# A change to a kernel

A Trainium2 kernel in Tile. Each change is traced through the code before it is run; then its result is given, and at the end why.

## The reference

~~~python
import math
import jax, jax.numpy as jnp
from jax import lax
import numpy as np
D_MODEL = 2048
BATCH = 1
SEQ = 256
DEPTH = 1
D_RNN = 2048
RNN_BLOCKS = 16
RNN_BLOCK_W = D_RNN // RNN_BLOCKS
CONV_W = 4
LRU_C = 8.0
HEAD_DIM = 128
HEADS_PER_GROUP = 8
DILATED_GROUPS = ((128, 1), (512, 4), (2048, 16))
N_GROUPS = len(DILATED_GROUPS)
N_ATTN_HEADS = N_GROUPS * HEADS_PER_GROUP
D_QKV = N_ATTN_HEADS * HEAD_DIM
D_ATTN_OUT = HEADS_PER_GROUP * HEAD_DIM
ATTN_BLOCK = 128
ROPE_THETA = 500000.0
ROT_DIM = HEAD_DIM // 4
NORM_EPS = 1e-6
SPLIT_SIZES = (D_RNN, D_RNN, D_QKV, D_QKV, D_QKV, D_ATTN_OUT, D_MODEL, D_MODEL)
D_IN_TOTAL = 2 * D_RNN + 3 * D_QKV + D_ATTN_OUT + 2 * D_MODEL
kernel_name = "hybrid_rglru_dilated_attn_block"
def rms_norm(x, g):
    xf = x.astype(jnp.float32)
    y = xf * lax.rsqrt(jnp.mean(xf * xf, axis=-1, keepdims=True) + NORM_EPS)
    return (y * g.astype(jnp.float32)).astype(x.dtype)
def split_columns(p):
    offs, acc = [], 0
    for s in SPLIT_SIZES[:-1]:
        acc += s
        offs.append(acc)
    return jnp.split(p, offs, axis=-1)
def partial_rope(t, pos):
    half = ROT_DIM // 2
    inv = jnp.exp(-math.log(ROPE_THETA) * jnp.arange(half, dtype=jnp.float32) * (2.0 / ROT_DIM))
    ang = pos.astype(jnp.float32)[:, None] * inv[None, :]
    cos = jnp.cos(ang)[None, :, None, :]
    sin = jnp.sin(ang)[None, :, None, :]
    tr = t[..., :ROT_DIM].astype(jnp.float32)
    t1, t2 = tr[..., :half], tr[..., half:]
    rot = jnp.concatenate([t1 * cos - t2 * sin, t2 * cos + t1 * sin], axis=-1)
    return jnp.concatenate([rot.astype(t.dtype), t[..., ROT_DIM:]], axis=-1)
def rg_lru(u, conv_w, conv_b, w_rg, b_rg, w_ig, b_ig, lru_lambda):
    B, S, C = u.shape
    xc = lax.conv_general_dilated(
        u, conv_w[:, None, :].astype(u.dtype), window_strides=(1,), padding=[(CONV_W - 1, 0)],
        dimension_numbers=("NWC", "WIO", "NWC"), feature_group_count=C) + conv_b
    xb = xc.reshape(B, S, RNN_BLOCKS, RNN_BLOCK_W)
    r = jax.nn.sigmoid(jnp.einsum('bsnc,ncd->bsnd', xb, w_rg).reshape(B, S, C) + b_rg)
    i = jax.nn.sigmoid(jnp.einsum('bsnc,ncd->bsnd', xb, w_ig).reshape(B, S, C) + b_ig)
    log_a = -LRU_C * r.astype(jnp.float32) * jax.nn.softplus(-lru_lambda.astype(jnp.float32))
    a = jnp.exp(log_a)
    b = jnp.sqrt(-jnp.expm1(2.0 * log_a)) * (i * xc).astype(jnp.float32)
    def combine(left, right):
        a1, b1 = left
        a2, b2 = right
        return a1 * a2, a2 * b1 + b2
    _, h = lax.associative_scan(combine, (a, b), axis=1)
    return h.astype(u.dtype)
def dilated_group_attention(q, k, v, window, dilation):
    B, S, H, D = q.shape
    L = S // dilation
    steps = window // dilation
    n_blk = -(-L // ATTN_BLOCK)
    Lp = n_blk * ATTN_BLOCK
    def to_blocks(t):
        t = t.reshape(B, L, dilation, H, D).transpose(0, 2, 1, 3, 4)
        t = jnp.pad(t, ((0, 0), (0, 0), (0, Lp - L), (0, 0), (0, 0)))
        return t.reshape(B, dilation, n_blk, ATTN_BLOCK, H, D)
    def with_prev(t):
        prev = jnp.pad(t, ((0, 0), (0, 0), (1, 0), (0, 0), (0, 0), (0, 0)))[:, :, :-1]
        return jnp.concatenate([prev, t], axis=3)
    qb = to_blocks(q).astype(jnp.float32)
    kk = with_prev(to_blocks(k)).astype(jnp.float32)
    vv = with_prev(to_blocks(v)).astype(jnp.float32)
    s = jnp.einsum('brnqhd,brnkhd->brnhqk', qb, kk) * (D ** -0.5)
    qi = jnp.arange(ATTN_BLOCK)[:, None]
    kj = jnp.arange(2 * ATTN_BLOCK)[None, :]
    dist = qi + ATTN_BLOCK - kj
    key_pos = jnp.arange(n_blk)[:, None, None] * ATTN_BLOCK + kj[None] - ATTN_BLOCK
    valid = (dist >= 0)[None] & (dist <= steps)[None] & (key_pos >= 0)
    s = jnp.where(valid[None, None, :, None], s, -1e30)
    m = jnp.max(s, axis=-1)
    p = jnp.exp(s - m[..., None])
    l = jnp.sum(p, axis=-1)
    o = jnp.einsum('brnhqk,brnkhd->brnqhd', p, vv) / jnp.swapaxes(l, -1, -2)[..., None]
    log_den = jnp.swapaxes(m + jnp.log(l), -1, -2)
    def from_blocks(t):
        rest = t.shape[4:]
        t = t.reshape((B, dilation, Lp) + rest)[:, :, :L]
        t = jnp.moveaxis(t, 1, 2)
        return t.reshape((B, S) + rest)
    return from_blocks(o), from_blocks(log_den)
def setup_inputs(seed: int = 0) -> dict:
    key = jax.random.key(seed)
    ks = jax.random.split(key, 16)
    f32 = jnp.float32
    nrm = lambda k, shape, scale: jax.random.normal(k, shape, f32) * scale
    u = jax.random.uniform(ks[8], (DEPTH, D_RNN), f32, 0.9, 0.999)
    s = u ** (1.0 / LRU_C)
    lru_lambda = jnp.log(s) - jnp.log1p(-s)
    return {
        "x": jax.random.normal(ks[0], (BATCH, SEQ, D_MODEL), f32),
        "ln_pre_g": 1.0 + nrm(ks[1], (DEPTH, D_MODEL), 0.02),
        "w_in": nrm(ks[2], (DEPTH, D_MODEL, D_IN_TOTAL), D_MODEL ** -0.5),
        "conv_w": nrm(ks[3], (DEPTH, CONV_W, D_RNN), CONV_W ** -0.5),
        "conv_b": nrm(ks[4], (DEPTH, D_RNN), 0.02),
        "w_rg": nrm(ks[5], (DEPTH, RNN_BLOCKS, RNN_BLOCK_W, RNN_BLOCK_W), RNN_BLOCK_W ** -0.5),
        "b_rg": nrm(ks[6], (DEPTH, D_RNN), 0.02),
        "w_ig": nrm(ks[7], (DEPTH, RNN_BLOCKS, RNN_BLOCK_W, RNN_BLOCK_W), RNN_BLOCK_W ** -0.5),
        "b_ig": nrm(ks[9], (DEPTH, D_RNN), 0.02),
        "lru_lambda": lru_lambda,
        "w_rnn_out": nrm(ks[10], (DEPTH, D_RNN, D_MODEL), D_RNN ** -0.5),
        "w_attn_out": nrm(ks[11], (DEPTH, D_ATTN_OUT, D_MODEL), D_ATTN_OUT ** -0.5),
        "w_o": nrm(ks[12], (DEPTH, D_MODEL, D_MODEL), D_MODEL ** -0.5),
        "ln_post_g": 1.0 + nrm(ks[13], (DEPTH, D_MODEL), 0.02),
    }
def reference(x, ln_pre_g, w_in, conv_w, conv_b, w_rg, b_rg, w_ig, b_ig, lru_lambda,
              w_rnn_out, w_attn_out, w_o, ln_post_g):
    B, S, _ = x.shape
    pos = jnp.arange(S)
    for layer in range(DEPTH):
        h = rms_norm(x, ln_pre_g[layer])
        proj = jnp.einsum('bsd,de->bse', h, w_in[layer])
        rnn_x, rnn_gate, q, k, v, attn_gate, g_rnn, g_attn = split_columns(proj)
        hr = rg_lru(rnn_x, conv_w[layer], conv_b[layer], w_rg[layer], b_rg[layer],
                    w_ig[layer], b_ig[layer], lru_lambda[layer])
        y_rnn = jnp.einsum('bsc,cd->bsd', hr * jax.nn.silu(rnn_gate), w_rnn_out[layer])
        q = partial_rope(q.reshape(B, S, N_ATTN_HEADS, HEAD_DIM), pos)
        k = partial_rope(k.reshape(B, S, N_ATTN_HEADS, HEAD_DIM), pos)
        v = v.reshape(B, S, N_ATTN_HEADS, HEAD_DIM)
        q = q.reshape(B, S, N_GROUPS, HEADS_PER_GROUP, HEAD_DIM)
        k = k.reshape(B, S, N_GROUPS, HEADS_PER_GROUP, HEAD_DIM)
        v = v.reshape(B, S, N_GROUPS, HEADS_PER_GROUP, HEAD_DIM)
        outs, dens = [], []
        for g, (window, dilation) in enumerate(DILATED_GROUPS):
            o_g, d_g = dilated_group_attention(q[:, :, g], k[:, :, g], v[:, :, g], window, dilation)
            outs.append(o_g)
            dens.append(d_g)
        alpha = jax.nn.softmax(jnp.stack(dens, axis=0), axis=0)
        o = jnp.sum(alpha[..., None] * jnp.stack(outs, axis=0), axis=0)
        o = o.reshape(B, S, D_ATTN_OUT).astype(x.dtype)
        y_attn = jnp.einsum('bsc,cd->bsd', o * jax.nn.silu(attn_gate), w_attn_out[layer])
        merged = jax.nn.sigmoid(g_rnn) * y_rnn + jax.nn.sigmoid(g_attn) * y_attn
        y = jnp.einsum('bsd,de->bse', merged, w_o[layer])
        x = x + rms_norm(y, ln_post_g[layer])
    return x
_drawn_inputs = setup_inputs
def setup_inputs(seed=0):
    import zlib
    import numpy as np
    out = dict(_drawn_inputs(seed))
    spreads = {}
    factors = {'b_rg': 8.0, 'b_ig': 8.0, 'ln_post_g': 3.925}
    for name, (base, spread) in spreads.items():
        noise = np.random.default_rng([zlib.crc32(name.encode()), seed]).standard_normal(out[name].shape)
        drawn = base * np.exp(spread * noise) if base else spread * noise
        out[name] = __import__('jax').numpy.asarray(drawn.astype(out[name].dtype))
    for name, factor in factors.items():
        out[name] = (out[name] * factor).astype(out[name].dtype)
    return out
~~~

## The kernel

This version passes the check below.

~~~python
import math
from contextlib import ExitStack
import concourse.bass as bass
import concourse.tile as tile
from concourse import mybir
from concourse._compat import with_exitstack
F32 = mybir.dt.float32
F32R = mybir.dt.float32r
AF = mybir.ActivationFunctionType
ALU = mybir.AluOpType
AX = mybir.AxisListType
P = 128
D = 2048
S = 256
NK = D // P
GRP = 512
HD = 128
NH = 8
NG = 3
ROT = 32
EPS = 1e-6
SCALE = HD ** -0.5
OFF_RX = 0
OFF_RG = 2048
OFF_Q = 4096
OFF_K = OFF_Q + 3072
OFF_V = OFF_K + 3072
OFF_AG = OFF_V + 3072
OFF_GR = OFF_AG + 1024
OFF_GA = OFF_GR + 2048
CW, CB, BR, BI, LAM, GP = 0, 4, 5, 6, 7, 8
NPAR = 9
WARM = 15
AHEAD = 3
@with_exitstack
def hybrid_block(ctx: ExitStack, tc: tile.TileContext, x, xt, par, g_post, w_in, w_rg, w_ig,
                 w_rnn_out, w_attn_out, w_o, masks, trig, out):
    nc = tc.nc
    ctx.enter_context(tc.manual_schedule(engines={mybir.EngineType.SP, mybir.EngineType.PE, mybir.EngineType.Activation, mybir.EngineType.DVE,
                                          mybir.EngineType.Pool}))
    const = ctx.enter_context(tc.tile_pool(name="const", bufs=1))
    big = ctx.enter_context(tc.tile_pool(name="big", bufs=1))
    raw = ctx.enter_context(tc.tile_pool(name="raw", bufs=3))
    spl = ctx.enter_context(tc.tile_pool(name="spl", bufs=4))
    work = ctx.enter_context(tc.tile_pool(name="work", bufs=2))
    ps_acc = ctx.enter_context(tc.tile_pool(name="ps_acc", bufs=2, space=bass.MemoryType.PSUM))
    ps_aux = ctx.enter_context(tc.tile_pool(name="ps_aux", bufs=4, space=bass.MemoryType.PSUM))
    NBIG = 28
    def bigt(name, dt=F32):
        return big.tile([P, 1024], dt, name=name, tag="big", bufs=NBIG)
    def split(src, name, eng=None):
        h, l = bigt(f"{name}h", F32R), bigt(f"{name}l", F32R)
        nc.scalar.activation(h, src, AF.Copy)
        (eng or nc.vector).tensor_tensor(l, src, h.bitcast(F32), op=ALU.subtract)
        return h, l
    def turn(dst, srcs, name):
        tr = work.tile([P, 2, 4, P], F32, name=f"tr{name}", tag="turn")
        for t in range(2):
            nc.vector.transpose(tr[:, t].rearrange("p e n -> p (e n)"), srcs[t])
        d4 = dst.rearrange("p (t b n) -> p t b n", t=2, b=4)
        for b in range(4):
            yield 1.0
            for e in range(4):
                nc.sync.dma_start(d4[e * 32:(e + 1) * 32, :, b, :], tr[b * 32:(b + 1) * 32, :, e, :])
    def split_turned(t, name):
        h, l = bigt(f"{name}h", F32R), bigt(f"{name}l", F32R)
        src, h4, l4 = (a.rearrange(f"p ({o}) -> p u c i", u=8, c=4, i=32)
                       for a, o in ((t, "u c i"), (h, "c u i"), (l, "c u i")))
        nc.scalar.activation(h4, src, AF.Copy)
        nc.vector.tensor_tensor(l4, src, h4.bitcast(F32), op=ALU.subtract)
        return h, l
    jobs = []
    now = [0]
    def tick():
        now[0] += 1
        heavy = True
        for job in list(jobs):
            if job[0] <= now[0] and (heavy or job[2]):
                heavy = heavy and job[2]
                step(job)
    def step(job):
        try:
            d = next(job[1])
            job[2] = isinstance(d, float)
            job[0] = now[0] + int(d)
        except StopIteration:
            jobs.remove(job)
    def spawn(gen):
        job = [now[0], gen, False]
        jobs.append(job)
        step(job)
    def finish_jobs():
        while jobs:
            tick()
    ones = const.tile([P, P], F32, name="ones")
    nc.gpsimd.memset(ones, 1.0)
    warm = ps_aux.tile([P, GRP], F32, name="warm", tag="aux")
    for _ in range(WARM):
        nc.tensor.matmul(warm[:, 0:P], ones, ones, start=True, stop=True)
    par_sb = const.tile([P, NPAR, NK], F32, name="par_sb")
    xh, xl = [], []
    sq = [bigt("sq0"), bigt("sq1")]
    nc.sync.dma_start(par_sb, par)
    def load_x(q, n):
        t, h, l = bigt(f"xr{q}"), bigt(f"xh{q}", F32R), bigt(f"xl{q}", F32R)
        for k0 in range(0, 4, n):
            r0 = q * 512 + k0 * P
            nc.sync.dma_start(t[:, k0 * S:(k0 + n) * S].rearrange("p (k n) -> p k n", n=S),
                              xt[r0:r0 + n * P, :].rearrange("(k p) n -> p k n", p=P))
            yield
        for k in range(4):
            s = slice(k * S, (k + 1) * S)
            gk = par_sb[:, GP, q * 4 + k:q * 4 + k + 1]
            nc.scalar.activation(h[:, s], t[:, s], AF.Copy, scale=gk)
            nc.vector.scalar_tensor_tensor(l[:, s], t[:, s], gk, h[:, s].bitcast(F32), op0=ALU.mult, op1=ALU.subtract)
            xh.append(h[:, s])
            xl.append(l[:, s])
            if k == 3:
                nc.gpsimd.tensor_tensor(sq[min(q, 1)], t, t, op=ALU.mult)
                if q:
                    nc.gpsimd.tensor_tensor(sq[0], sq[0], sq[1], op=ALU.add)
            if (k + 1) % n == 0 or n == 4:
                yield
    plan = []
    for half in range(2):
        for g in range(NG):
            c0 = g * 1024 + half * GRP
            plan += [(w_in, OFF_Q + c0, NK, f"q{g}{half}"), (w_in, OFF_K + c0, NK, f"k{g}{half}")]
        plan += [(w_in, OFF_V + g * 1024 + half * GRP, NK, f"v{g}{half}") for g in range(NG)]
        plan.append((w_in, OFF_AG + half * GRP, NK, f"ag{half}"))
    plan += [(w_in, OFF_GA + j * GRP, NK, f"ga{j}") for j in range(4)]
    for j in range(4):
        plan += [(w_in, OFF_RX + j * GRP, NK, f"rx{j}"), (w_in, OFF_RG + j * GRP, NK, f"rg{j}")]
        if j < 2:
            plan += [(w_attn_out, jj * GRP, 8, f"ao{jj}") for jj in (2 * j, 2 * j + 1)]
        elif j == 2:
            plan.append((w_in, OFF_GR, NK, "gr0"))
    plan += [(w_in, OFF_GR + j * GRP, NK, f"gr{j}") for j in range(1, 4)]
    plan += [(w_rnn_out, j * GRP, NK, f"ro{j}") for j in range(4)]
    plan += [(w_o, j * GRP, range(3), f"o{j}") for j in range(2)] + [(w_o, j * GRP, [3], f"o{j}") for j in range(2)]
    plan += [(w_o, j * GRP, NK, f"o{j}") for j in range(2, 4)]
    def raw_stream():
        first = True
        for w, col0, nk, tag in plan:
            for kq in range(nk // 4) if isinstance(nk, int) else nk:
                t = raw.tile([P, 4, GRP], F32, name=f"raw_{tag}_{kq}", tag="raw")
                n = 4 if not first else 1 if kq == 0 else 2
                xs = load_x(kq, n) if first else iter(())
                for k0 in range(0, 4, n):
                    next(xs, None)
                    r0 = (kq * 4 + k0) * P
                    nc.sync.dma_start(t[:, k0:k0 + n, :], w[r0:r0 + n * P, col0:col0 + GRP]
                                      .rearrange("(k p) n -> p k n", p=P))
                yield tag, kq * 4, n, t, xs
            first = False
    def weight_stream():
        raws, queue = raw_stream(), []
        while True:
            while len(queue) < 3:
                r = next(raws, None)
                if r is None:
                    break
                queue.append(r)
            if not queue:
                return
            tag, kk0, n, t, xs = queue[0]
            for k in range(0, 4, 2):
                h = spl.tile([P, 2, GRP], F32R, name=f"wh_{tag}_{kk0 + k}", tag="wh")
                l = spl.tile([P, 2, GRP], F32R, name=f"wl_{tag}_{kk0 + k}", tag="wl")
                m = min(n, 2)
                for i in range(0, 2, m):
                    next(xs, None)
                    src = t[:, k + i:k + i + m, :]
                    nc.scalar.activation(h[:, i:i + m, :], src, AF.Copy)
                    nc.vector.tensor_tensor(l[:, i:i + m, :], src, h[:, i:i + m, :].bitcast(F32), op=ALU.subtract)
                if k == 2:
                    queue.pop(0)
                    for r in raws:
                        queue.append(r)
                        break
                yield tag, kk0 + k, [(h[:, kk, :], l[:, kk, :]) for kk in range(2)]
    stream = weight_stream()
    ready = []
    def next_pair(tag):
        while len(ready) <= AHEAD:
            p = next(stream, None)
            if p is None:
                break
            ready.append(p)
        p = ready.pop(0)
        assert p[0] == tag
        return p[1], p[2]
    def mm_tok(acc, t, k, lh, ll, wh, wl, nk):
        ts = slice(t * P, (t + 1) * P)
        acc = acc[t] if isinstance(acc, list) else acc[:, t, :]
        nc.tensor.matmul(acc, lh[k][:, ts], wh, start=(k == 0), stop=False)
        nc.tensor.matmul(acc, lh[k][:, ts], wl, start=False, stop=False)
        nc.tensor.matmul(acc, ll[k][:, ts], wh, start=False, stop=(k == nk - 1))
    def proj_tok(lh, ll, nk, tag, acc=None, steps=None):
        if acc is None:
            acc = ps_acc.tile([P, 2, GRP], F32, name=f"acc_{tag}", tag="acc")
        for _ in range(steps or nk // 2):
            k0, pair = next_pair(tag)
            for kk, (wh, wl) in enumerate(pair):
                for t in range(2):
                    mm_tok(acc, t, k0 + kk, lh, ll, wh, wl, nk)
            tick()
        return acc
    def proj_chan(tag):
        acc = ps_acc.tile([P, 4, S], F32, name=f"acc_{tag}", tag="acc")
        for _ in range(NK // 2):
            k0, pair = next_pair(tag)
            for kk, (wh, wl) in enumerate(pair):
                k = k0 + kk
                for c in range(4):
                    cs = slice(c * P, (c + 1) * P)
                    nc.tensor.matmul(acc[:, c, :], wh[:, cs], xh[k], start=(k == 0 and c % 2 == 0),
                                     stop=False, skip_group_check=True)
                    nc.tensor.matmul(acc[:, c, :], wh[:, cs], xl[k], start=False, stop=False,
                                     skip_group_check=True)
                    nc.tensor.matmul(acc[:, c, :], wl[:, cs], xh[k], start=False, stop=(k == NK - 1),
                                     skip_group_check=True)
            tick()
        return acc
    mask_sb = const.tile([P, 2, GRP], F32, name="mask_sb")
    trig_sb = const.tile([P, 2, 2, ROT], F32, name="trig_sb")
    rstd = const.tile([P, 2], F32, name="rstd")
    rstd_bc = const.tile([P, S], F32, name="rstd_bc")
    def norm_stats(kind, acc):
        s = sq[0]
        nc.gpsimd.tensor_tensor(s[:, 0:512], s[:, 0:512], s[:, 512:1024], op=ALU.add)
        nc.gpsimd.tensor_tensor(s[:, 0:256], s[:, 0:256], s[:, 256:512], op=ALU.add)
        yield 5
        pb = ps_aux.tile([P, 512], F32, name="pb", tag="aux")
        nc.tensor.matmul(pb[:, 0:S], ones, s[:, 0:S], start=True, stop=True)
        for t in range(2):
            nc.tensor.matmul(pb[:, S + t:S + t + 1], s[:, t * P:(t + 1) * P], ones[:, 0:1], start=False, stop=True,
                             skip_group_check=True)
        for dst, src in ((rstd_bc, pb[:, 0:S]), (rstd, pb[:, S:S + 2])):
            nc.vector.tensor_scalar(dst, src, 1.0 / D, EPS, op0=ALU.mult, op1=ALU.add)
        for dst in (rstd_bc, rstd):
            nc.scalar.activation(dst, dst, AF.Sqrt)
            nc.vector.reciprocal(dst, dst)
        yield 1
        yield from qk_group(kind, 0, 0, acc)
    sp = const.tile([P, 4, NK], F32, name="sp")
    def softplus():
        lam = par_sb[:, LAM, :]
        e, z, z2, acc = (sp[:, i, :] for i in range(4))
        yield 3
        nc.vector.tensor_scalar(z, lam, -1.0, None, op0=ALU.mult)
        nc.vector.tensor_tensor(z, z, lam, op=ALU.max)
        nc.scalar.activation(e, z, AF.Exp, scale=-1.0)
        yield 1
        nc.vector.tensor_scalar(z, e, 2.0, None, op0=ALU.add)
        nc.vector.reciprocal(z, z)
        nc.vector.tensor_tensor(z, z, e, op=ALU.mult)
        nc.vector.tensor_tensor(z2, z, z, op=ALU.mult)
        nc.vector.tensor_scalar(acc, z2, 1.0 / 19, 1.0 / 17, op0=ALU.mult, op1=ALU.add)
        for n in (15, 13, 11, 9, 7, 5, 3, 1):
            nc.vector.tensor_tensor(acc, acc, z2, op=ALU.mult)
            nc.vector.tensor_scalar(acc, acc, 1.0 / n, None, op0=ALU.add)
            if n % 4 == 3:
                yield 2
        nc.vector.tensor_tensor(acc, acc, z, op=ALU.mult)
        nc.vector.tensor_scalar(e, lam, -1.0, 0.0, op0=ALU.mult, op1=ALU.max)
        nc.vector.scalar_tensor_tensor(e, acc, 2.0, e, op0=ALU.mult, op1=ALU.add)
        nc.vector.tensor_scalar(e, e, -8.0, None, op0=ALU.mult)
    def natural(ap):
        return ap.rearrange("p (l q r) -> p r q l", l=16, q=4, r=4)
    def classes(ap):
        return ap.rearrange("p (r q l) -> p r q l", l=16, q=4, r=4)
    hsv = {}
    def load_gates(j):
        gw = bigt(f"gw{j}")
        for i, w in enumerate((w_rg, w_ig)):
            nc.sync.dma_start(gw[:, i * 512:(i + 1) * 512].rearrange("p (n d) -> p n d", d=P),
                              w[j * 4:j * 4 + 4].rearrange("n c d -> c n d"))
        return gw
    def rnn_front(j, acc, gw, nsp):
        u, xc = bigt(f"u{j}"), bigt(f"xc{j}")
        for c in range(4):
            cs = slice(c * S, (c + 1) * S)
            nc.vector.tensor_tensor(natural(u[:, cs]), classes(acc[:, c, :]), classes(rstd_bc), op=ALU.mult)
        gwh, gwl = split(gw, f"gw{j}", nc.gpsimd)
        for c in range(4):
            yield 1
            n, c0 = j * 4 + c, c * S
            def pp(i):
                return par_sb[:, i, n:n + 1]
            nc.gpsimd.tensor_scalar(xc[:, c0:c0 + S], u[:, c0:c0 + S], pp(CW + 3), pp(CB), op0=ALU.mult, op1=ALU.add)
            for back in (1, 2, 3):
                nc.vector.scalar_tensor_tensor(xc[:, c0 + back:c0 + S], u[:, c0:c0 + S - back], pp(CW + 3 - back),
                                               xc[:, c0 + back:c0 + S], op0=ALU.mult, op1=ALU.add)
        yield 1
        xch, xcl = split(xc, f"xc{j}")
        yield 2
        rt, it = bigt(f"rt{j}"), bigt(f"it{j}")
        for c in range(4):
            if c:
                yield 1
            n = j * 4 + c
            cs = slice(c * S, (c + 1) * S)
            pg = ps_aux.tile([P, 2, S], F32, name=f"pg{n}", tag="aux")
            for i in range(2):
                ws = slice((i * 4 + c) * P, (i * 4 + c + 1) * P)
                nc.tensor.matmul(pg[:, i, :], gwh[:, ws], xch[:, cs], start=(i == 0), stop=False, skip_group_check=True)
                nc.tensor.matmul(pg[:, i, :], gwh[:, ws], xcl[:, cs], start=False, stop=False, skip_group_check=True)
                nc.tensor.matmul(pg[:, i, :], gwl[:, ws], xch[:, cs], start=False, stop=True, skip_group_check=True)
            nc.scalar.activation(rt[:, cs], pg[:, 0, :], AF.Sigmoid, bias=par_sb[:, BR, n:n + 1])
            nc.scalar.activation(it[:, cs], pg[:, 1, :], AF.Sigmoid, bias=par_sb[:, BI, n:n + 1])
        nc.gpsimd.tensor_tensor(it, it, xc, op=ALU.mult)
        yield 1
        a, th = bigt(f"a{j}"), bigt(f"th{j}")
        for c in range(4):
            if c == 2:
                yield 2
            n = j * 4 + c
            cs = slice(c * S, (c + 1) * S)
            nc.scalar.activation(a[:, cs], rt[:, cs], AF.Exp, scale=nsp[:, n:n + 1])
            nc.scalar.activation(th[:, cs], rt[:, cs], AF.Tanh, scale=nsp[:, n:n + 1])
        nc.gpsimd.tensor_tensor(rt, a, a, op=ALU.mult)
        yield 2
        nc.vector.scalar_tensor_tensor(th, rt, 1.0, th, op0=ALU.add, op1=ALU.mult)
        yield 1
        nc.scalar.activation(th, th, AF.Sqrt, scale=-1.0)
        yield 2
        nc.vector.tensor_tensor(it, it, th, op=ALU.mult)
        yield 1
        h = bigt(f"h{j}")
        hsv[j] = h
        for c in range(4):
            cs = slice(c * S, (c + 1) * S)
            nc.vector.tensor_tensor_scan(h[:, cs], a[:, cs], it[:, cs], 0.0, ALU.mult, ALU.add)
    rnn_h, rnn_l = {}, {}
    def rnn_back(j, acc):
        z = bigt(f"z{j}")
        z4 = z.rearrange("p (c n) -> p c n", n=S)
        nc.vector.tensor_tensor(z4, acc, rstd_bc.unsqueeze(1).to_broadcast([P, 4, S]), op=ALU.mult)
        sg = bigt(f"sg{j}")
        nc.scalar.activation(sg, z, AF.Sigmoid)
        nc.gpsimd.tensor_tensor(z, z, sg, op=ALU.mult)
        yield 2
        while j not in hsv:
            yield 1
        yield 1
        for c in range(4):
            cs = slice(c * S, (c + 1) * S)
            nc.vector.tensor_tensor(classes(z[:, cs]), classes(z[:, cs]), natural(hsv[j][:, cs]), op=ALU.mult)
        yield 1
        h, l = split(z, f"rn{j}", nc.gpsimd)
        for c in range(4):
            rnn_h[j * 4 + c] = h[:, c * S:(c + 1) * S]
            rnn_l[j * 4 + c] = l[:, c * S:(c + 1) * S]
    qkv = {}
    def qk_group(kind, g, half, acc):
        tr = bigt(f"{kind}T{g}{half}")
        hf = ROT // 2
        rs = []
        for t in range(2):
            if t:
                yield 1
            r = work.tile([P, 4, 4, 32], F32, name=f"{kind}r{g}{half}{t}", tag="rope")
            nc.scalar.activation(r.rearrange("p e h j -> p h e j"), acc[:, t, :].rearrange("p (h e j) -> p h e j", h=4, e=4),
                                 AF.Copy, scale=rstd[:, t:t + 1])
            m = work.tile([P, 2, 4, ROT], F32, name=f"{kind}m{g}{half}{t}", tag="ropem")
            rot = r[:, 0]
            cosb = trig_sb[:, t, 0, :].unsqueeze(1).to_broadcast([P, 4, ROT])
            nc.vector.tensor_tensor(m[:, 0], rot, cosb, op=ALU.mult)
            for o in range(2):
                sn = trig_sb[:, t, 1, o * hf:(o + 1) * hf].unsqueeze(1).to_broadcast([P, 4, hf])
                nc.vector.tensor_tensor(m[:, 1, :, o * hf:(o + 1) * hf], rot[:, :, (1 - o) * hf:(2 - o) * hf], sn,
                                        op=ALU.mult)
            nc.vector.tensor_tensor(rot, m[:, 0], m[:, 1], op=ALU.add)
            rs.append(r.rearrange("p e h j -> p (e h j)"))
        yield from turn(tr, rs, f"{kind}{g}{half}")
        yield 3
        if g == 0:
            qkv[kind, g, half] = tuple(a.rearrange("p (c n) -> p c n", c=4) for a in split_turned(tr, f"{kind}s{half}"))
        elif kind == "q":
            q = bigt(f"qc{g}{half}")
            nc.gpsimd.tensor_copy(q.rearrange("p (h u i) -> p u h i", h=4, u=8), tr.rearrange("p (u h i) -> p u h i", u=8, h=4))
            qkv[kind, g, half] = q.rearrange("p (h n) -> p h n", h=4)
        else:
            qkv[kind, g, half] = tr.rearrange("p (t b h i) -> p t b h i", t=2, b=4, h=4)
    def v_group(g, half, acc):
        v = bigt(f"v{g}{half}")
        v4 = v.rearrange("p (t h d) -> p t h d", t=2, d=HD)
        for t in range(2):
            nc.scalar.activation(v4[:, t].rearrange("p h d -> p (h d)"), acc[:, t, :], AF.Copy,
                                 scale=rstd[:, t:t + 1])
        qkv["v", g, half] = v4
    sgate = {}
    def attn_gate(half, acc):
        z = bigt(f"agz{half}")
        sg = bigt(f"ags{half}")
        z3, s3 = (a.rearrange("p (t n) -> p t n", n=GRP) for a in (z, sg))
        for t in range(2):
            nc.scalar.activation(z3[:, t], acc[:, t, :], AF.Copy, scale=rstd[:, t:t + 1])
            nc.scalar.activation(s3[:, t], acc[:, t, :], AF.Sigmoid, scale=rstd[:, t:t + 1])
        nc.vector.tensor_tensor(z, z, sg, op=ALU.mult)
        sgate[half] = z3
    prob, rden = {}, {}
    def scores(half, hh):
        h = half * 4 + hh
        rden[h] = const.tile([P, 2, 4], F32, name=f"rd{h}")
        (qh, ql), (kh, kl) = qkv["q", 0, half], qkv["k", 0, half]
        exs = []
        for t in range(2):
            if t:
                yield 1
            ts = slice(t * P, (t + 1) * P)
            st = rden[h][:, t]
            ss = ps_aux.tile([P, GRP], F32, name=f"ss{h}{t}", tag="aux")
            nc.tensor.matmul(ss[:, :S], qh[:, hh, ts], kh[:, hh, :], start=True, stop=False)
            nc.tensor.matmul(ss[:, :S], qh[:, hh, ts], kl[:, hh, :], start=False, stop=False)
            nc.tensor.matmul(ss[:, :S], ql[:, hh, ts], kh[:, hh, :], start=False, stop=True)
            for g in (1, 2):
                nc.tensor.matmul(ss[:, (g + 1) * P:(g + 2) * P], qkv["q", g, half][:, hh, ts],
                                 qkv["k", g, half][:, t, :, hh, :], start=True, stop=True)
            sm = work.tile([P, GRP], F32, name=f"sm{h}{t}", tag="sm")
            nc.vector.tensor_tensor_reduce(out=sm, in0=ss, in1=mask_sb[:, t], scale=1.0, scalar=-3e38, op0=ALU.add,
                                           op1=ALU.max, accum_out=st[:, 0:1])
            nc.vector.tensor_scalar(st[:, 1:2], st[:, 0:1], -SCALE, None, op0=ALU.mult)
            ex = work.tile([P, GRP], F32, name=f"ex{h}{t}", tag="ex")
            nc.scalar.activation(ex.rearrange("p (e c j) -> p c e j", e=4, c=4),
                                 sm.rearrange("p (c e j) -> p c e j", c=4, e=4),
                                 AF.Exp, bias=st[:, 1:2], scale=SCALE, accum_out=st[:, 2:3])
            exs.append(ex)
        yield 1
        nc.vector.reciprocal(rden[h][:, :, 3:4], rden[h][:, :, 2:3])
        pt = bigt(f"pt{h}")
        yield from turn(pt, exs, f"p{h}")
        yield 3
        prob[h] = bigt(f"pr{h}").rearrange("p (t c n) -> p t c n", t=2, c=4)
        for t in range(2):
            nc.gpsimd.tensor_copy(prob[h][:, t].rearrange("p c (b i) -> p b c i", b=4),
                                  pt[:, t * GRP:(t + 1) * GRP].rearrange("p (b c i) -> p b c i", b=4, c=4))
    aoh, aol = {}, {}
    og = {}
    def weighted(half, hh):
        h = half * 4 + hh
        if hh == 0:
            og[half] = [work.tile([P, 4, 4, 32], F32, name=f"og{half}{t}", tag="og") for t in range(2)]
        oo = ps_aux.tile([P, GRP], F32, name=f"oo{h}", tag="aux")
        for t in range(2):
            ts = slice(t * P, (t + 1) * P)
            for c, (g, kt) in enumerate(((0, 0), (0, 1), (1, t), (2, t))):
                nc.tensor.matmul(oo[:, ts], prob[h][:, t, c, :], qkv["v", g, half][:, kt, hh, :],
                                 start=(c == 0 and t == 0), stop=(c == 3), skip_group_check=True)
        for t in range(2):
            ts = slice(t * P, (t + 1) * P)
            nc.vector.scalar_tensor_tensor(og[half][t][:, :, hh, :], oo[:, ts].rearrange("p (e j) -> p e j", e=4),
                                           rden[h][:, t, 3:4],
                                           sgate[half][:, t, hh * HD:(hh + 1) * HD].rearrange("p (e j) -> p e j", e=4),
                                           op0=ALU.mult, op1=ALU.mult)
        if hh == 3:
            yield 1
            ot = bigt(f"ot{half}")
            yield from turn(ot, [o.rearrange("p e h j -> p (e h j)") for o in og[half]], f"o{half}")
            yield 3
            h, l = split_turned(ot, f"at{half}")
            for c in range(4):
                aoh[half * 4 + c], aol[half * 4 + c] = (a[:, c * S:(c + 1) * S] for a in (h, l))
    def after(n, gen):
        yield n
        yield from gen
    for half in range(2):
        for g in range(NG):
            if half == 0 and g == 0:
                spawn(norm_stats("q", proj_tok(xh, xl, NK, "q00")))
                nc.sync.dma_start(trig_sb, trig)
                nc.sync.dma_start(mask_sb, masks)
                spawn(qk_group("k", g, half, proj_tok(xh, xl, NK, "k00")))
            else:
                spawn(qk_group("q", g, half, proj_tok(xh, xl, NK, f"q{g}{half}")))
                spawn(qk_group("k", g, half, proj_tok(xh, xl, NK, f"k{g}{half}")))
        for hh in range(4):
            spawn(after(9, scores(half, hh)))
        for g in range(NG):
            v_group(g, half, proj_tok(xh, xl, NK, f"v{g}{half}"))
        attn_gate(half, proj_tok(xh, xl, NK, f"ag{half}"))
        for hh in range(4):
            spawn(after(2, weighted(half, hh)))
    def gate(j, nm):
        acc = proj_tok(xh, xl, NK, f"{nm}{j}")
        s = bigt(f"{nm}{j}").rearrange("p (t n) -> p t n", n=GRP)
        for t in range(2):
            nc.scalar.activation(s[:, t], acc[:, t, :], AF.Sigmoid, scale=rstd[:, t:t + 1])
        return s
    nsp = sp[:, 0, :]
    spawn(after(2, softplus()))
    ya = [gate(j, "ga") for j in range(4)]
    finish_jobs()
    def y_attn(j):
        acc = proj_tok(aoh, aol, 8, f"ao{j}")
        for t in range(2):
            nc.vector.tensor_tensor(ya[j][:, t], acc[:, t, :], ya[j][:, t], op=ALU.mult)
    gr = []
    for j in range(4):
        gw = load_gates(j)
        spawn(rnn_front(j, proj_chan(f"rx{j}"), gw, nsp))
        spawn(rnn_back(j, proj_chan(f"rg{j}")))
        if j < 2:
            y_attn(2 * j)
            y_attn(2 * j + 1)
        elif j == 2:
            gr.append(gate(0, "gr"))
    for j in range(1, 4):
        gr.append(gate(j, "gr"))
    finish_jobs()
    mh, ml = {}, {}
    def merge(j, acc):
        m3, mt, ms = gr[j], bigt(f"mt{j}"), []
        for t in range(2):
            if t:
                yield 1
            nc.vector.tensor_tensor(m3[:, t], acc[:, t, :], m3[:, t], op=ALU.mult)
            m = work.tile([P, GRP], F32, name=f"m{j}{t}", tag="ex")
            nc.vector.tensor_tensor(m.rearrange("p (e c j) -> p c e j", e=4, c=4), *(
                a[:, t].rearrange("p (c e j) -> p c e j", c=4, e=4) for a in (m3, ya[j])), op=ALU.add)
            ms.append(m)
        yield from turn(mt, ms, f"m{j}")
        yield 3
        h, l = split_turned(mt, f"m{j}")
        for c in range(4):
            mh[j * 4 + c], ml[j * 4 + c] = (a[:, c * S:(c + 1) * S] for a in (h, l))
    gp = [bigt(f"gp{i}") for i in range(2)]
    xres = [[bigt(f"xres{t}{i}") for i in range(2)] for t in range(2)]
    def load_last():
        for i in range(2):
            nc.sync.dma_start(gp[i], g_post[i * 1024:(i + 1) * 1024].partition_broadcast(P))
            yield 5
        for t in range(2):
            for i in range(2):
                nc.sync.dma_start(xres[t][i], x[t * P:(t + 1) * P, i * 1024:(i + 1) * 1024])
                yield 4
    for j in range(4):
        spawn(merge(j, proj_tok(rnn_h, rnn_l, NK, f"ro{j}")))
    spawn(after(2, load_last()))
    y = [[bigt(f"y{t}{i}") for i in range(2)] for t in range(2)]
    fin = const.tile([P, 2, 8], F32, name="fin")
    eps = const.tile([P, 1], F32, name="eps")
    nc.gpsimd.memset(eps, EPS)
    def square(j, t, acc):
        s2 = work.tile([P, GRP], F32, name=f"sq{j}{t}", tag="sm")
        nc.scalar.activation(s2, acc, AF.Square, accum_out=fin[:, t, j:j + 1])
    def gain(j, t, acc):
        cs = slice((j % 2) * GRP, (j % 2 + 1) * GRP)
        nc.vector.tensor_tensor(y[t][j // 2][:, cs], acc, gp[j // 2][:, cs], op=ALU.mult)
    def last(t, acc):
        f = fin[:, t]
        square(3, t, acc)
        nc.vector.tensor_scalar(f[:, 5:6], f[:, 3:4], f[:, 4:5], 1.0 / D, op0=ALU.add, op1=ALU.mult)
        nc.scalar.activation(f[:, 6:7], f[:, 5:6], AF.Sqrt, bias=eps)
        gain(3, t, acc)
        nc.vector.reciprocal(f[:, 7:8], f[:, 6:7])
        for j in (1, 0, 2, 3):
            cs = slice((j % 2) * GRP, (j % 2 + 1) * GRP)
            yj, xj = y[t][j // 2][:, cs], xres[t][j // 2][:, cs]
            if j == 0:
                nc.scalar.activation(yj, yj, AF.Copy, scale=f[:, 7:8])
                nc.gpsimd.tensor_tensor(yj, yj, xj, op=ALU.add)
            else:
                nc.vector.scalar_tensor_tensor(yj, yj, f[:, 7:8], xj, op0=ALU.mult, op1=ALU.add)
        for j in (1, 2, 0, 3):
            cs = slice((j % 2) * GRP, (j % 2 + 1) * GRP)
            nc.sync.dma_start(out[t * P:(t + 1) * P, j * GRP:(j + 1) * GRP], y[t][j // 2][:, cs])
    accs = [proj_tok(mh, ml, NK, f"o{j}", steps=6) for j in range(2)]
    for j in range(3):
        acc = proj_tok(mh, ml, NK, f"o{j}", *((accs[j], 2) if j < 2 else ()))
        for t in range(2):
            square(j, t, acc[:, t, :])
            gain(j, t, acc[:, t, :])
    finish_jobs()
    for t in range(2):
        nc.vector.tensor_reduce(fin[:, t, 4:5], fin[:, t, 0:3], axis=AX.X, op=ALU.add)
    acc = [ps_aux.tile([P, GRP], F32, name=f"acc_o3{t}", tag="aux") for t in range(2)]
    held = []
    for i in range(NK // 2):
        k0, pair = next_pair("o3")
        if i < NK // 4:
            for kk, (wh, wl) in enumerate(pair):
                for t in range(2):
                    mm_tok(acc, t, k0 + kk, mh, ml, wh, wl, NK)
        else:
            held.append((k0, pair))
    for t in range(2):
        for k0, pair in held:
            for kk, (wh, wl) in enumerate(pair):
                mm_tok(acc, t, k0 + kk, mh, ml, wh, wl, NK)
        last(t, acc[t])
_INS = ["x", "xt", "par", "g_post", "w_in", "w_rg", "w_ig", "w_rnn_out", "w_attn_out", "w_o", "masks", "trig"]
def _constants():
    import numpy as np
    n = np.arange(S)
    tok = (n // 64) + 4 * ((n % 64) // 16) + 16 * (n % 16)
    masks = np.full((2, P, GRP), -1e30, np.float32)
    for t in range(2):
        q = tok[t * P:(t + 1) * P][:, None]
        own = tok[t * P:(t + 1) * P][None, :]
        d0 = q - tok[None, :]
        d1 = q - own
        masks[t, :, :S][(d0 >= 0) & (d0 <= 128)] = 0.0
        masks[t, :, S:S + P][(d1 >= 0) & (d1 % 4 == 0) & (d1 <= 512)] = 0.0
        masks[t, :, S + P:][(d1 >= 0) & (d1 % 16 == 0) & (d1 <= 2048)] = 0.0
    half = ROT // 2
    inv = np.exp(np.float32(-math.log(500000.0)) * np.arange(half, dtype=np.float32) * np.float32(2.0 / ROT))
    ang = tok.astype(np.float32)[:, None] * inv[None, :].astype(np.float32)
    cos, sin = np.cos(ang), np.sin(ang)
    trig = np.stack([np.concatenate([cos, cos], 1), np.concatenate([-sin, sin], 1)], 1).astype(np.float32)
    trig = trig.reshape(2, P, 2, ROT).transpose(1, 0, 2, 3)
    return np.ascontiguousarray(masks.transpose(1, 0, 2)), np.ascontiguousarray(trig)
def kernel(x, ln_pre_g, w_in, conv_w, conv_b, w_rg, b_rg, w_ig, b_ig, lru_lambda,
           w_rnn_out, w_attn_out, w_o, ln_post_g):
    import numpy as np
    import concourse.bacc as bacc
    from concourse.bass_utils import run_bass_kernel_spmd as run
    x = np.asarray(x)
    xp = np.ascontiguousarray(x[0].reshape(16, 4, 4, D).transpose(2, 1, 0, 3).reshape(S, D))
    rows = [np.asarray(conv_w)[0], np.asarray(conv_b), np.asarray(b_rg), np.asarray(b_ig),
            np.asarray(lru_lambda), np.asarray(ln_pre_g)]
    par = np.concatenate(rows, 0).reshape(NPAR, NK, P).transpose(2, 0, 1)
    masks, trig = _constants()
    given = {
        "x": xp, "xt": xp.T, "par": par, "g_post": np.asarray(ln_post_g)[0], "w_in": np.asarray(w_in)[0],
        "w_rg": np.asarray(w_rg)[0], "w_ig": np.asarray(w_ig)[0], "w_rnn_out": np.asarray(w_rnn_out)[0],
        "w_attn_out": np.asarray(w_attn_out)[0], "w_o": np.asarray(w_o)[0], "masks": masks, "trig": trig,
    }
    nc = bacc.Bacc("TRN2", target_bir_lowering=False, num_devices=1)
    arrays, args = {}, []
    for name in _INS:
        a = np.ascontiguousarray(given[name])
        arrays[f"in_{name}_dram"] = a
        args.append(nc.dram_tensor(f"in_{name}_dram", a.shape, mybir.dt.from_np(a.dtype), kind="ExternalInput").ap())
    args.append(nc.dram_tensor("out_0_dram", (S, D), F32, kind="ExternalOutput").ap())
    with tile.TileContext(nc, schedule_with_timeline_sim=True) as tc:
        hybrid_block(tc, *args)
    r = run(nc, [arrays], core_ids=[0])
    got = r.results[0]["out_0_dram"]
    return np.ascontiguousarray(got.reshape(4, 4, 16, D).transpose(2, 1, 0, 3)).reshape(1, S, D)
~~~

## The check

Each version is built for the chip and then run in the instruction-level simulator with its race detector on. The run must end, and the outputs must be finite and agree with the reference within bounds. A version can fail by a data race, a semaphore race, a deadlock, NaN or inf, wrong values, a read of memory that it has not written, or a refusal by the build. The simulator fills memory that was never written with NaN and refuses most reads of bytes that still belong to an earlier tile. Tile gives a tile its slot at its first write; tiles of one tag take their slots in the order in which the code first writes them, while other ready work may be reordered; a deadlock over slots is found when the kernel is built.

## Change 1, to the kernel above

~~~diff
--- before.py
+++ after.py
@@ -30,7 +30,7 @@
 OFF_GA = OFF_GR + 2048
 CW, CB, BR, BI, LAM, GP = 0, 4, 5, 6, 7, 8
 NPAR = 9
-WARM = 15
+WARM = 9
 AHEAD = 3
 @with_exitstack
 def hybrid_block(ctx: ExitStack, tc: tile.TileContext, x, xt, par, g_post, w_in, w_rg, w_ig,
@@ -94,15 +94,18 @@
             tick()
     ones = const.tile([P, P], F32, name="ones")
     nc.gpsimd.memset(ones, 1.0)
+    first = const.tile([P, 1], F32, name="first")
+    nc.scalar.activation(first, ones[:, 0:1], AF.Copy)
     warm = ps_aux.tile([P, GRP], F32, name="warm", tag="aux")
     for _ in range(WARM):
         nc.tensor.matmul(warm[:, 0:P], ones, ones, start=True, stop=True)
     par_sb = const.tile([P, NPAR, NK], F32, name="par_sb")
     xh, xl = [], []
     sq = [bigt("sq0"), bigt("sq1")]
-    nc.sync.dma_start(par_sb, par)
     def load_x(q, n):
         t, h, l = bigt(f"xr{q}"), bigt(f"xh{q}", F32R), bigt(f"xl{q}", F32R)
+        if q == 0:
+            nc.sync.dma_start(par_sb, par)
         for k0 in range(0, 4, n):
             r0 = q * 512 + k0 * P
             nc.sync.dma_start(t[:, k0 * S:(k0 + n) * S].rearrange("p (k n) -> p k n", n=S),
@@ -147,10 +150,13 @@
                 n = 4 if not first else 1 if kq == 0 else 2
                 xs = load_x(kq, n) if first else iter(())
                 for k0 in range(0, 4, n):
-                    next(xs, None)
+                    if n > 1:
+                        next(xs, None)
                     r0 = (kq * 4 + k0) * P
                     nc.sync.dma_start(t[:, k0:k0 + n, :], w[r0:r0 + n * P, col0:col0 + GRP]
                                       .rearrange("(k p) n -> p k n", p=P))
+                    if n == 1:
+                        next(xs)
                 yield tag, kq * 4, n, t, xs
             first = False
     def weight_stream():
@@ -169,10 +175,13 @@
                 l = spl.tile([P, 2, GRP], F32R, name=f"wl_{tag}_{kk0 + k}", tag="wl")
                 m = min(n, 2)
                 for i in range(0, 2, m):
-                    next(xs, None)
+                    if m == 2:
+                        next(xs, None)
                     src = t[:, k + i:k + i + m, :]
                     nc.scalar.activation(h[:, i:i + m, :], src, AF.Copy)
                     nc.vector.tensor_tensor(l[:, i:i + m, :], src, h[:, i:i + m, :].bitcast(F32), op=ALU.subtract)
+                    if m == 1:
+                        next(xs)
                 if k == 2:
                     queue.pop(0)
                     for r in raws:
@@ -374,7 +383,7 @@
             nc.vector.tensor_tensor(rot, m[:, 0], m[:, 1], op=ALU.add)
             rs.append(r.rearrange("p e h j -> p (e h j)"))
         yield from turn(tr, rs, f"{kind}{g}{half}")
-        yield 3
+        yield 5
         if g == 0:
             qkv[kind, g, half] = tuple(a.rearrange("p (c n) -> p c n", c=4) for a in split_turned(tr, f"{kind}s{half}"))
         elif kind == "q":
@@ -403,6 +412,8 @@
     prob, rden = {}, {}
     def scores(half, hh):
         h = half * 4 + hh
+        while ("k", 2, half) not in qkv or ("q", 2, half) not in qkv:
+            yield 1
         rden[h] = const.tile([P, 2, 4], F32, name=f"rd{h}")
         (qh, ql), (kh, kl) = qkv["q", 0, half], qkv["k", 0, half]
         exs = []
@@ -476,7 +487,7 @@
                 spawn(qk_group("q", g, half, proj_tok(xh, xl, NK, f"q{g}{half}")))
                 spawn(qk_group("k", g, half, proj_tok(xh, xl, NK, f"k{g}{half}")))
         for hh in range(4):
-            spawn(after(9, scores(half, hh)))
+            spawn(after(3, scores(half, hh)))
         for g in range(NG):
             v_group(g, half, proj_tok(xh, xl, NK, f"v{g}{half}"))
         attn_gate(half, proj_tok(xh, xl, NK, f"ag{half}"))
@@ -540,8 +551,6 @@
     spawn(after(2, load_last()))
     y = [[bigt(f"y{t}{i}") for i in range(2)] for t in range(2)]
     fin = const.tile([P, 2, 8], F32, name="fin")
-    eps = const.tile([P, 1], F32, name="eps")
-    nc.gpsimd.memset(eps, EPS)
     def square(j, t, acc):
         s2 = work.tile([P, GRP], F32, name=f"sq{j}{t}", tag="sm")
         nc.scalar.activation(s2, acc, AF.Square, accum_out=fin[:, t, j:j + 1])
@@ -551,21 +560,22 @@
     def last(t, acc):
         f = fin[:, t]
         square(3, t, acc)
-        nc.vector.tensor_scalar(f[:, 5:6], f[:, 3:4], f[:, 4:5], 1.0 / D, op0=ALU.add, op1=ALU.mult)
-        nc.scalar.activation(f[:, 6:7], f[:, 5:6], AF.Sqrt, bias=eps)
-        gain(3, t, acc)
-        nc.vector.reciprocal(f[:, 7:8], f[:, 6:7])
-        for j in (1, 0, 2, 3):
-            cs = slice((j % 2) * GRP, (j % 2 + 1) * GRP)
+        nc.scalar.activation(f[:, 5:6], f[:, 3:4], AF.Sqrt, bias=f[:, 4:5], scale=1.0 / D)
+        nc.vector.reciprocal(f[:, 6:7], f[:, 5:6])
+        hw = GRP // 2
+        for j, c0, c1 in ((1, 0, hw), (1, hw, GRP), (0, 0, GRP), (2, 0, GRP), (3, 0, GRP)):
+            if j == 3:
+                gain(3, t, acc)
+            cs = slice((j % 2) * GRP + c0, (j % 2) * GRP + c1)
             yj, xj = y[t][j // 2][:, cs], xres[t][j // 2][:, cs]
             if j == 0:
-                nc.scalar.activation(yj, yj, AF.Copy, scale=f[:, 7:8])
+                nc.scalar.activation(yj, yj, AF.Copy, scale=f[:, 6:7])
                 nc.gpsimd.tensor_tensor(yj, yj, xj, op=ALU.add)
             else:
-                nc.vector.scalar_tensor_tensor(yj, yj, f[:, 7:8], xj, op0=ALU.mult, op1=ALU.add)
-        for j in (1, 2, 0, 3):
-            cs = slice((j % 2) * GRP, (j % 2 + 1) * GRP)
-            nc.sync.dma_start(out[t * P:(t + 1) * P, j * GRP:(j + 1) * GRP], y[t][j // 2][:, cs])
+                nc.vector.scalar_tensor_tensor(yj, yj, f[:, 6:7], xj, op0=ALU.mult, op1=ALU.add)
+        for j, c0, c1 in ((1, 0, hw), (1, hw, GRP), (2, 0, GRP), (0, 0, GRP), (3, 0, GRP)):
+            cs = slice((j % 2) * GRP + c0, (j % 2) * GRP + c1)
+            nc.sync.dma_start(out[t * P:(t + 1) * P, j * GRP + c0:j * GRP + c1], y[t][j // 2][:, cs])
     accs = [proj_tok(mh, ml, NK, f"o{j}", steps=6) for j in range(2)]
     for j in range(3):
         acc = proj_tok(mh, ml, NK, f"o{j}", *((accs[j], 2) if j < 2 else ()))
~~~

### Trace

**Step 1, the diff in order.**
1. `WARM` goes from 15 to 9: fewer warm matmuls into `warm` (tag "aux").
2. A new const tile `first` [128,1], written by a ScalarE Copy from `ones[:, 0:1]`. The `par_sb` load moves into `load_x`, under `q == 0`.
3. `raw_stream`: for n == 1 the weight DMA precedes `next(xs)`, which now has no default.
4. `weight_stream`: for m == 1 the weight split precedes `next(xs)`.
5. `qk_group`: `yield 3` becomes `yield 5`.
6. `scores`: a polling loop on `qkv`; spawn delay 9 becomes 3.
7. `eps` and its memset are removed.
8. `last`: new statistics arithmetic, `gain(3)` moved, column 1 done in halves, output DMAs regrouped.

**Step 2, warm-up and `first`.** Nothing in the printed code reads `warm`, so its trip count carries no value. `first` reads `ones`, whose memset stands one line above; the cross-engine dependency is Tile's to synchronise. The name `first` inside `raw_stream` is assigned there and so is local to that function; no capture of the tile. Nobody reads `first` again. It grows SBUF by a padded small tile while `eps` of the same shape goes.

**Step 3, who writes `par_sb` before its first read?** `gk = par_sb[:, GP, ...]` is read in the second half of `load_x`. The generator's first `next` for q = 0 issues `nc.sync.dma_start(par_sb, par)` before any yield, and the reads come after four load yields. The write precedes the read in program order, under the same name. `softplus` and `rnn_front` come far later.

**Step 4, do the bare `next(xs)` calls run out?** For q = 0, n = 1: the load loop yields at k0 = 0, 1, 2, 3; the second loop yields after k = 0, 1, 2, 3 because `(k + 1) % 1 == 0`. That is 8 yields. Calls: 4 in `raw_stream`, and 2 per k-step times 2 steps = 4 in `weight_stream`. The eighth call reaches the eighth yield, with no StopIteration. For q = 1: two load yields, two more at k = 1 and k = 3, called twice and twice, as before. `xh` holds entries 0 and 1 by the time the first pair is yielded, and `mm_tok` consumes pairs only after that. The order of `sq` writes stays q = 0, 1, 2, 3.

**Step 5, does polling starve or misorder jobs?** Put T = 0 where the k2 job of a half is spawned. It yields 1; at T1 it does its second token half and yields 1.0; T2 to T5 issue the four DMA groups; then `yield 5` makes it due at T10, where `qkv["k",2,half]` is set. The q2 job was spawned 8 ticks sooner and ends at T2. Scores job 0 is due at T3, polls, and uses the one heavy step of each tick through T9. At T10 the k2 job stands earlier in `jobs`, so it takes the heavy step first. The poll therefore cannot hold back the thing it waits for.

**Step 6, is `prob` ready for `weighted`?** Scores 0: T11 t = 0, T12 t = 1, T13 transposes, T14 to T17 DMA groups, final at T20. Scores 1: T14, T15, T16, DMAs T17 to T20, final T23. Scores 2: T17, T18, T19, DMAs T20 to T23, final T26. Scores 3 is shut out at T20 and T23: t = 0 at T21, t = 1 at T22, transposes at T24, DMAs T25 to T28, final at T31. Three v projections and the gate take 32 ticks; `after(2, ...)` makes the first `weighted` due at T34. `prob[3]` exists at T31, so no missing key, by three ticks. The same count serves half 1.

**Step 7, slots of tag "big".** At T22 of half 0 the live tiles are 8 of x, 8 of q/k, v0 and v1, `pr0`, `pt1`, `pt2`: 21 of 28. At T31: 8 x, 3 v, 4 `pr`, and the q/k tiles have had their last read at T22. Half 1 adds two for `at0h`, `at0l`. The longer `yield 5` overlaps one more `tr`. No program-order peak reaches 28, so no slot cycle is seen.

**Step 8, `last`: coverage and ordering.** Column groups: j = 1 in [0,256) and [256,512), j = 0, j = 2, then `gain(3, t, acc)` immediately before j = 3 is read. `gain(3)` writes `y[t][1][:, 512:1024]`, and the j = 3 operation reads exactly that. The five DMAs cover columns 512:768, 768:1024, 1024:1536, 0:512, 1536:2048: all 2048. `f[:, 7:8]` is no longer used anywhere.

**Step 9, the new Sqrt operand.** The line is `nc.scalar.activation(f[:, 5:6], f[:, 3:4], AF.Sqrt, bias=f[:, 4:5], scale=1.0 / D)`. The Trainium skill's ScalarE activation page gives `func(scale * in + bias)`: the scale applies to the input and not to the bias. A [128,1] pointer bias is legal there. What does `f[:, 4:5]` hold? Its one writer is `nc.vector.tensor_reduce(fin[:, t, 4:5], fin[:, t, 0:3], axis=AX.X, op=ALU.add)`, untouched by the diff. Columns 0 to 2 come from `square`, `AF.Square` with `accum_out` and no scale. So column 4 is the raw sum of squares over 1536 columns.

The old line was `(f3 + f4) * (1/D)`, then plus EPS. The new value is f3/2048 + f4. With mean square r², f3 is about 512 r² and f4 about 1536 r². The old argument is r²; the new is 0.25 r² + 1536 r², about 1536 r². Its root is near 39.2 r, so the reciprocal is about 39 times too small. Is a 1/D or EPS folded into column 4 elsewhere? No printed line does so, and `square` is unchanged.

**Step 10, effect on the output.** The normalised term carries `ln_post_g` scaled by 3.925, so its entries should be around 4; they come out near 0.1 and are added to x of order 1. All is finite: the argument is a positive sum, so the missing EPS produces no infinity. Every row and column of both t is affected.

**Step 11, weighing.** Stream order, job timing, slots and column coverage hold up. The bias that escapes the 1/D factor is certain on every schedule and ruins the residual branch. The forecast is a clean build and run with finite, wrong outputs.

Verdict before the run: it gives wrong values (chance of passing: 2 in 100).

### Result

The version gave wrong values.

~~~text
output 0 (1, 256, 2048): relative error 9.445e-01 (under 2e-2 is asked for); farthest at (0, 235, 563): -0.5559081435203552 for -19.182113647460938
~~~

## Trying a fix

Step 9 found it: `bias=f[:, 4:5]` is a raw sum that escapes `scale=1.0 / D`. Near-lost normalised terms fit -0.556 for -19.182 and relative error 0.9445. A repair must put 1/D and EPS into column 4 beside its `tensor_reduce`, keeping the shorter chain in `last`.

~~~diff
--- before.py
+++ after.py
@@ -586,4 +586,5 @@
     for t in range(2):
         nc.vector.tensor_reduce(fin[:, t, 4:5], fin[:, t, 0:3], axis=AX.X, op=ALU.add)
+        nc.vector.tensor_scalar(fin[:, t, 4:5], fin[:, t, 4:5], 1.0 / D, EPS, op0=ALU.mult, op1=ALU.add)
     acc = [ps_aux.tile([P, GRP], F32, name=f"acc_o3{t}", tag="aux") for t in range(2)]
     held = []
~~~

The root's argument becomes f3/D + f4/D + EPS, the reference's mean plus EPS. The new line rewrites [128,1] in place and adds no tile; Tile orders it after the reduce and before the Sqrt. A hidden second value fault is unlikely: a gain of 3.925 cut by about 39 against x of order 1 predicts an error near 0.944, which the message shows. Chance of passing: 96 in 100.

The patched version passed the check.

The run confirms the patch for the check; the patched version was not run on a chip. It cures the fault with two more [128,1] Vector instructions, giving up no part of the change. The cause's "must put 1/D and EPS into column 4" is too strong: `last` could instead add columns 3 and 4 and scale the sum, as before the change, at a longer chain.

## Why change 1 failed

The rule is `func(scale * in + bias)`, from the Trainium skill's ScalarE page: a bias that is one term of the sum to be scaled must already carry the factor, and an epsilon must enter with the input or with the bias. Before the change, `tensor_scalar` added both columns and multiplied the sum by `1.0 / D`, and the `eps` tile was the bias, so nothing escaped. A chip would compute the same wrong sum; it was not run there.

The trace in hindsight. Step 9 decided it, and its numbers hold.

Step 6 is false in "by three ticks": the four `weighted` jobs fall due at T34, but one heavy step runs per tick, so `prob[3]` is first read at T37, six ticks after T31. Its conclusion stands.

Step 7's "No program-order peak reaches 28" is false: T22 (21), T31 (15) and two more for half 1 were counted, never the rnn phase. When `rnn_back` of j = 3 first runs, the live tiles are 8 of x, 4 of `ya`, 6 of `rn`, `gr0`, `gwh`, `gwl`, `xc`, `xch`, `xcl`, `rt`, `it`, `z` and `sg`: 28, which is exactly `NBIG` and still fits. The diff does not touch that phase, and the conclusion that there is no slot cycle stands.

The pass of the patched version, which keeps the stream order, `yield 5`, the polling and the regrouped DMAs, settles those doubts for the check, though no run tested any of these hunks alone.

To carry over. When a scale and a sum are folded into one ScalarE activation with a pointer bias, check that the bias column already carries the factor, because the scale multiplies only the input, and that any epsilon of the formula still enters through one of the two.
